# A change to a kernel

A Trainium2 kernel in raw Bass. Each change is traced through the code before it is run; then its result is given, and at the end why.

## The inputs

From the reference program:

~~~python
D_MODEL = 2048
BATCH = 1
SEQ = 256
DEPTH = 1
RMS_EPS = 1e-6
ROPE_THETA = 10000.0
MIX_WIDTH = D_MODEL
HG_WIDTH = MIX_WIDTH // 2
HG_DK = 128
HG_DV = 128
HG_HEADS = HG_WIDTH // HG_DV
HG_CHUNK = 64
NSA_WIDTH = MIX_WIDTH - HG_WIDTH
NSA_DH = 64
NSA_HEADS = NSA_WIDTH // NSA_DH
NSA_KV = 2
NSA_REP = NSA_HEADS // NSA_KV
CMP_LEN = 32
CMP_STRIDE = 16
CMP_HIDDEN = 256
SEL_LEN = 64
SEL_TOP = 16
WINDOW = 512
Q_BLOCK = 128
MEM_LEN = 256
X_HEADS = 4
X_DH = 128
D_FF = ((8 * D_MODEL // 3) + 255) // 256 * 256
IN_SIZES = (HG_HEADS * HG_DK, HG_HEADS * HG_DK, HG_WIDTH, HG_WIDTH,
            NSA_WIDTH,
            NSA_KV * NSA_DH, NSA_KV * NSA_DH,
            NSA_KV * NSA_DH, NSA_KV * NSA_DH,
            NSA_KV * NSA_DH, NSA_KV * NSA_DH,
            NSA_HEADS * 3)
D_IN = sum(IN_SIZES)
kernel_name = "hybrid_hgrn2_nsa_macaron_layer"
~~~

The reference program's inputs, by name, type and shape:

~~~text
x: float32 [1, 256, 2048]
mem: float32 [1, 256, 2048]
positions: int32 [1, 256]
ffn1_norm: float32 [1, 2048]
ffn1_w_gate: float32 [1, 2048, 5632]
ffn1_w_up: float32 [1, 2048, 5632]
ffn1_w_down: float32 [1, 5632, 2048]
mix_norm: float32 [1, 2048]
w_in: float32 [1, 2048, 5936]
hgrn_lb_logits: float32 [2, 1024]
hgrn_out_norm: float32 [1, 1024]
nsa_cmp_pe: float32 [1, 32, 64]
nsa_cmp_k_w1: float32 [1, 2048, 256]
nsa_cmp_k_w2: float32 [1, 256, 64]
nsa_cmp_v_w1: float32 [1, 2048, 256]
nsa_cmp_v_w2: float32 [1, 256, 64]
w_out: float32 [1, 2048, 2048]
xattn_norm: float32 [1, 2048]
mem_norm: float32 [1, 2048]
xattn_wq: float32 [1, 2048, 512]
xattn_wk: float32 [1, 2048, 512]
xattn_wv: float32 [1, 2048, 512]
xattn_wo: float32 [1, 512, 2048]
ffn2_norm: float32 [1, 2048]
ffn2_w_gate: float32 [1, 2048, 5632]
ffn2_w_up: float32 [1, 2048, 5632]
ffn2_w_down: float32 [1, 5632, 2048]
final_norm: float32 [2048]
~~~

## The kernel

This version passes the check below. Parts that the changes do not touch are left out, as marked.

~~~python
from contextlib import ExitStack
import concourse.bass as bass
from concourse import mybir
P = 128
F32 = mybir.dt.float32
F32R = mybir.dt.float32r
I32 = mybir.dt.int32
U8 = mybir.dt.uint8
ALU = mybir.AluOpType
ACT = mybir.ActivationFunctionType
AX_X = mybir.AxisListType.X
D = 2048
SEQ = 256
NT = SEQ // P
MEM = 256
EPS = 1e-6
D_FF = 5632
HG_HEADS, HG_D = 8, 128
HG_W = HG_HEADS * HG_D
NSA_HEADS, NSA_KV, DH = 16, 2, 64
REP = NSA_HEADS // NSA_KV
CMP_LEN, CMP_STRIDE, CMP_HIDDEN = 32, 16, 256
N_CMP = (SEQ - CMP_LEN) // CMP_STRIDE + 1
CPAD = 16
X_HEADS, X_DH = 4, 128
D_IN = 4 * HG_W + NSA_HEADS * DH + 6 * NSA_KV * DH + NSA_HEADS * 3
C_NSA = 4 * HG_W
C_KV = NSA_HEADS * DH
# ... lines 29 to 37 left out
NW = 512
KT_U = 2
SLOTS = 4
KD = D // P
KF = D_FF // P
U_G = KD // KT_U
U_D = KF // KT_U
FF_CHUNKS = D_FF // NW
D_CHUNKS = D // NW
# ... lines 47 to 52 stand in the diff
CMP = -1
MID = ([(g, j) for g in range(5) for j in range(U_G)] + [(5, j) for j in range(6)]
       + [(CMP, j) for j in range(U_G)] + [(5, j) for j in range(6, U_G)]
# ... lines 56 to 72 left out
U_MEMK = U_OUT + U_G * D_CHUNKS
U_XQ = U_MEMK + U_G
U_MEMV = U_XQ + U_G
# ... lines 76 to 82 stand in the diff
GATE2 = -2
XO_GATE = ((0, 0), (0, 1), (1, 0), (1, 1), (2, 0), (2, 1), (GATE2, 0), (GATE2, 1), (3, 0), (3, 1))
assert len(XO_GATE) == U_XOG * D_CHUNKS + 2
U_DN2 = U_GU2 + 2 * U_G * FF_CHUNKS
U_END = U_DN2 + U_D * D_CHUNKS
B_H1 = 0
# ... lines 89 to 93 left out
B_H2 = B_F2N + 4
# ... lines 95 to 98 left out
LEVELS = [1, 2, 4, 8, 16, 32, 64]
CB = 32
N_IN = 5
def layer_program(nc, a, c, out):
    with ExitStack() as ctx:
        def sem(name):
            return ctx.enter_context(nc.semaphore(name))
        arena = ctx.enter_context(nc.sbuf_tensor("arena", [P, 206 * 1024], U8))
        base = (nc.sbuf_base - 206 * 1024 + 63) // 64 * 64
        at = [base]
        def put(name, shape, dt, size=4):
            n = size
            for s in shape[1:]:
                n *= s
# ... lines 113 to 119 stand in the diff
        xt_end = at[0]
        w_raw_at = at[0]
        w_raw = put("w_raw", [P, SLOTS, KT_U, NW], F32)
        w_hi = put("w_hi", [P, SLOTS, KT_U, NW], F32R)
        w_lo = put("w_lo", [P, SLOTS, KT_U, NW], F32R)
# ... lines 125 to 131 stand in the diff
        mem_x = [nc.alloc_sbuf_tensor_at(f"mem_x{i}", [P, NT, NW], F32, offset=keep + 4096 * i) for i in range(2)]
        memt_raw = [nc.alloc_sbuf_tensor_at(f"memt_raw{i}", [P, 4, MEM], F32, offset=keep + 4096 * i) for i in range(2)]
# ... lines 134 to 146 left out
        var = put("var", [P, 6, NT], F32)
        std = put("std", [P, 6, NT], F32)
# ... lines 149 to 154 stand in the diff
        ffT_lo = put("ffT_lo", [P, KF, SEQ], F32R)
        ff_end = at[0]
# ... lines 157 to 183 left out
        gate = place("gate", [P, NT, NSA_HEADS, 3], o2 + 7680)
# ... lines 185 to 225 left out
        psum = ctx.enter_context(nc.psum_tensor("psum", [P, 8, 512], F32))
        pair = [psum[:, 0:2, :], psum[:, 2:4, :]]
        turn = [psum[:, 4:6, :].rearrange("p b (k t) -> p (b k) t", t=SEQ),
                psum[:, 6:8, :].rearrange("p b (k t) -> p (b k) t", t=SEQ)]
        gate2 = psum[:, 6:8, :]
        hturn = [psum[:, 4 + 2 * b:6 + 2 * b, :].rearrange("p b (k t) -> p (b k) t", t=SEQ) for b in range(2)]
# ... lines 232 to 237 stand in the diff
        turn_lo = sem("turn_lo")
        const_loaded = sem("const_loaded")
# ... lines 240 to 244 left out
        mem_sq = sem("mem_sq")
# ... lines 246 to 249 left out
        xs_lo = sem("xs_lo")
        x_loaded = [sem(f"x_loaded{i}") for i in range(4)]
        sq_done = sem("sq_done")
# ... lines 253 to 260 left out
        gate_ready = sem("gate_ready")
        h_ready = sem("h_ready")
        x_ready = sem("x_ready")
# ... lines 264 to 339 left out
        xo_lo = sem("xo_lo")
# ... lines 341 to 347 left out
        fn_loaded = sem("fn_loaded")
        fn_applied = sem("fn_applied")
        out_scaled = sem("out_scaled")
        out_ready = sem("out_ready")
        stored = sem("stored")
# ... lines 353 to 360 stand in the diff
                if not first:
                    sp.wait_ge(w_lo_ready, u - (SLOTS - 1))
                sp.dma_start(w_raw[:, slot, :, 0:src.shape[2]], src).then_inc(w_loaded[slot], 16)
            def load_mem(i):
                sp.dma_start(mem_x[i % 2][:], a["mem"][:, i * NW:(i + 1) * NW].rearrange("(t p) n -> p t n", p=P))\
                  .then_inc(mem_loaded[i % 2], 16)
            def load_memt(i):
                sp.dma_start(memt_raw[i % 2][:], a["memt"][4 * P * i:4 * P * (i + 1), :].rearrange("(k p) t -> p k t", p=P))\
                  .then_inc(memt_loaded[i % 2], 16)
            def load_xt(j):
# ... lines 371 to 413 stand in the diff
                    sp.dma_start(lvl_f32[:], c["lvl_mask"]).then_inc(mask_loaded, 16)
                src = cols(a["cw1"], j, 0, NW) if g == CMP else cols(a["w_in"], j, *IN_GROUPS[g])
                load(U_IN + i, (U_IN + i) % SLOTS, src)
            for i, (n, j) in enumerate(OUT_ORDER):
                u = U_OUT + i
                if i == OUT_NSA + SLOTS:
                    sp.wait_ge(unit_done, U_OUT + OUT_NSA)
# ... lines 421 to 423 left out
            for u0, w in ((U_MEMK, a["wk"]), (U_XQ, a["wq"]), (U_MEMV, a["wv"])):
                for j in range(U_G):
                    if u0 == U_MEMK and j in (0, 2):
                        sp.wait_ge(memt_lo, j // 2 + 1)
                        load_memt(j // 2 + 2)
# ... lines 429 to 440 stand in the diff
                sp.dma_start(out[rows, 0:C_ACT], x[:, t, 0:C_ACT]).then_inc(stored, 16)
                if t == 0:
                    sp.wait_ge(out_scaled, 1)
                    sp.dma_start(out[rows, C_ACT:D - NW], x[:, t, C_ACT:D - NW]).then_inc(stored, 16)
                sp.wait_ge(out_ready, 2 * t + 2)
                sp.dma_start(out[rows, D - NW:], hb[:, t, :]).then_inc(stored, 16)
            sp.wait_ge(stored, 16 * 6)
        @block.scalar
        def _(act):
            chain = [0]
            def link(ins):
                chain[0] += 1
                ins.then_inc(act_step, 1)
                act.wait_ge(act_step, chain[0])
            def split(u, slot, turn_no, first=False):
                act.wait_ge(w_loaded[slot], 16 * turn_no)
                if not first:
                    act.wait_ge(unit_done, u - (SLOTS - 1))
                nc.scalar.activation(w_hi[:, slot], w_raw[:, slot], ACT.Copy).then_inc(w_hi_ready, 1)
# ... lines 460 to 467 left out
            def take(b, pos, dst, kt, scale=None, junk=None):
                act.wait_ge(turned, b + 1)
                if scale is None:
                    nc.scalar.activation(dst[:, kt:kt + 4, :] if isinstance(kt, int) else dst[:, bass.ts(kt[0], 4), :],
                                         turn[pos], ACT.Copy).then_inc(turn_hi, 1)
                    return
                for j in range(4):
                    last = nc.scalar.activation(dst[:, kt + j, :], turn[pos][:, j, :], ACT.Copy,
                                                scale=vec[:, scale + j:scale + j + 1])
                last.then_inc(turn_hi, 1)
# ... lines 478 to 510 left out
            def mem_squares(n):
                act.wait_ge(mem_loaded[n % 2], 16 * (n // 2 + 1))
                for t in range(NT):
                    last = nc.scalar.activation(sg[:, t, :], mem_x[n % 2][:, t, :], ACT.Square,
                                                accum_out=ss[:, N_MEM, t, n:n + 1])
                last.then_inc(mem_sq, 1)
                act.wait_ge(mem_sq, n + 1)
# ... lines 518 to 520 left out
            for j in range(FIRST):
                for k in range(KT_U):
# ... lines 523 to 526 left out
                    kt, last = KT_U * j + k, k == KT_U - 1
                    nc.scalar.activation(xT_hi[:, kt, :], xt_raw[:, kt, :], ACT.Copy,
                                         scale=vec[:, V_F1 + kt:V_F1 + kt + 1]).then_inc(xs_hi if last else first_hi, 1)
                    if j == 0:
                        act.wait_ge(w_loaded[0] if k else w_first, 16)
                    elif k == 0:
                        act.wait_ge(w_loaded[j], 16)
                    nc.scalar.activation(w_hi[:, j, k, :], w_raw[:, j, k, :], ACT.Copy)\
                      .then_inc(w_hi_ready if last else first_hi, 1)
# ... lines 536 to 559 stand in the diff
                                act.wait_ge(x_loaded[X_SQ.index(k)], 16)
                                squares(x, N_F1, X_SQ.index(k))
# ... lines 562 to 584 stand in the diff
                        step(u0 + U_D * n + k)
                        if k == 4:
                            if n == 0:
                                take(b_h + FF_CHUNKS - 1, 0, ffT_hi, KF - 4)
                            elif b_x is not None:
                                take(b_x + n - 1, 0, xT_hi, 4 * (n - 1), s_x + 4 * (n - 1))
# ... lines 591 to 598 stand in the diff
                                act.wait_ge(lb_exp, 1)
                                nc.scalar.activation(lb_w[:, 2:4, :], lb_w[:, 0:2, :], ACT.Exp).then_inc(lb_exp, 1)
# ... lines 601 to 604 left out
                    if b_x is None and n == D_CHUNKS - 1:
                        nc.scalar.activation(std[:, norm, :], rstd[:, N_F2, :], ACT.Sqrt)
                        for t in range(NT):
                            act.wait_ge(fin_ready, t + 1)
                            nc.scalar.activation(sg[:, t, :], x[:, t, n * NW:(n + 1) * NW], ACT.Square,
                                                 accum_out=ss[:, norm, t, n:n + 1]).then_inc(fin_sq, 1)
                            act.wait_ge(fin_var, t + 1)
                            nc.scalar.activation(std[:, norm, t:t + 1], var[:, norm, t:t + 1], ACT.Sqrt).then_inc(fin_std, 1)
                            act.wait_ge(fin_rstd, t + 1)
                            nc.scalar.activation(x[:, t, C_ACT:D - NW], x[:, t, C_ACT:D - NW], ACT.Copy,
                                                 scale=rstd[:, norm, t:t + 1]).then_inc(out_scaled, 1)
                        return
                    act.wait_ge(x_ready, xr + n + 1)
# ... lines 618 to 844 left out
        def _(dve):
            chain = [0]
            def link(ins):
                chain[0] += 1
                ins.then_inc(dve_step, 1)
                dve.wait_ge(dve_step, chain[0])
            def split(u, slot):
                dve.wait_ge(w_hi_ready, u + 1)
                nc.vector.tensor_tensor(w_lo[:, slot], w_raw[:, slot], w_hi[:, slot].bitcast(F32), ALU.subtract)\
                  .then_inc(w_lo_ready, 1)
# ... lines 855 to 873 left out
            def take(b, pos, lo, klo, hi, khi, scale=None):
                dve.wait_ge(turn_hi, b + 1)
                if scale is None:
                    dyn = not isinstance(klo, int)
                    lo_v = lo[:, bass.ts(klo[0], 4), :] if dyn else lo[:, klo:klo + 4, :]
                    hi_v = hi[:, bass.ts(khi[0], 4), :] if dyn else hi[:, khi:khi + 4, :]
                    nc.vector.tensor_tensor(lo_v, turn[pos], hi_v.bitcast(F32), ALU.subtract).then_inc(turn_lo, 1)
                    return
                for j in range(4):
                    last = nc.vector.scalar_tensor_tensor(
                        out=lo[:, klo + j, :], in0=turn[pos][:, j, :], scalar=vec[:, scale + j:scale + j + 1],
                        in1=hi[:, khi + j, :].bitcast(F32), op0=ALU.mult, op1=ALU.subtract)
                last.then_inc(turn_lo, 1)
# ... lines 887 to 919 left out
            def trig_angles():
# ... lines 921 to 933 left out
                nc.vector.tensor_scalar(a2, a2, TWO_PI / 4, None, ALU.add).then_inc(trig_args, 1)
            nc.vector.memset(warm_up[:], 0.0).then_inc(warm_set, 1)
            nc.vector.memset(std[:, N_F1, :], 0.0).then_inc(warm, 1)
            for j in range(FIRST):
                for k in range(KT_U):
                    kt, last = KT_U * j + k, k == KT_U - 1
# ... lines 940 to 943 left out
                    lo = nc.vector.scalar_tensor_tensor(
                        out=xT_lo[:, kt, :], in0=xt_raw[:, kt, :], scalar=vec[:, V_F1 + kt:V_F1 + kt + 1],
                        in1=xT_hi[:, kt, :].bitcast(F32), op0=ALU.mult, op1=ALU.subtract)
                    if last:
                        lo.then_inc(xs_lo, 1)
# ... lines 949 to 951 left out
                    nc.vector.tensor_tensor(w_lo[:, j, k, :], w_raw[:, j, k, :], w_hi[:, j, k, :].bitcast(F32), ALU.subtract)\
                      .then_inc(w_lo_ready if last else first_lo, 1)
# ... lines 954 to 985 stand in the diff
                    last = nc.vector.scalar_tensor_tensor(out=xc, in0=src[:, t, :], scalar=factor, in1=xc,
                                                          op0=ALU.mult, op1=ALU.add)
                last.then_inc(x_ready, 1)
            def ffn_down(u0, b_h, b_x, s_x):
                for n in range(D_CHUNKS):
# ... lines 991 to 1004 left out
                                lower_bound()
                                trig_angles()
# ... lines 1007 to 1018 stand in the diff
            fill(4)
            take(B_MIXN + 3, 0, xT_lo, 12, xT_hi, 12, V_MIX + 12)
# ... lines 1021 to 1025 left out
            for t in range(NT):
                qv = z_n[:, t, 0:C_KV].rearrange("p (h x d) -> p h x d", x=2, d=DH // 2)
                kv = z_n[:, t, C_KV:C_GATE].rearrange("p (a b g x d) -> p a b g x d", a=3, b=2, g=2, x=2)
                for part in range(4):
                    v, n = (qv, NSA_HEADS) if part == 0 else (kv[:, part - 1, 0], NSA_KV)
                    t1, t2 = v[:, :, 0, :], v[:, :, 1, :]
# ... lines 1032 to 1370 left out
        def _(pe):
            def unit(u, slot, hi, khi, lo, klo, dst, width, first, last, by_tile=False):
                if by_tile:
                    pe.wait_ge(first_lo, u + 1)
                else:
                    pe.wait_ge(w_lo_ready, u + 1)
                for kk in range(KT_U):
                    if by_tile and kk:
                        pe.wait_ge(xs_lo, u + 1)
                        pe.wait_ge(w_lo_ready, u + 1)
                    for t in range(NT):
                        ts = slice(t * P, (t + 1) * P)
                        passes = ((hi[:, khi + kk, ts], w_hi), (hi[:, khi + kk, ts], w_lo), (lo[:, klo + kk, ts], w_hi))
                        for n, (act_t, w) in enumerate(passes):
                            mm = nc.tensor.matmul(dst[:, t, 0:width], act_t, w[:, slot, kk, 0:width],
                                                  start=(first and kk == 0 and n == 0),
                                                  stop=(last and kk == KT_U - 1 and n == 2))
                mm.then_inc(unit_done, 1)
            def half_unit(u, k0, dst, t, last):
                if t == 0:
                    pe.wait_ge(w_lo_ready, u + 1)
                ts = slice(t * P, (t + 1) * P)
                for kk in range(KT_U):
                    passes = ((ffT_hi[:, k0 + kk, ts], w_hi), (ffT_hi[:, k0 + kk, ts], w_lo), (ffT_lo[:, k0 + kk, ts], w_hi))
                    for n, (act_t, w) in enumerate(passes):
                        mm = nc.tensor.matmul(dst[:, t, :], act_t, w[:, u % SLOTS, kk, :], start=False,
                                              stop=(last and kk == KT_U - 1 and n == 2))
                if last:
                    mm.then_inc(fin_done, 1)
            def batch(b, pos, src, wait_taken=True):
                if wait_taken:
                    pe.wait_ge(turn_lo, b)
                for j in range(4):
                    for t in range(NT):
                        tr = nc.tensor.transpose(turn[pos][:, j, t * P:(t + 1) * P], src(j, t), ident[:])
                tr.then_inc(turned, 1)
            def x_tiles(n):
                return lambda j, t: x[:, t, (4 * n + j) * P:(4 * n + j + 1) * P]
# ... lines 1409 to 1445 stand in the diff
                        if n == 0 and k == 0:
                            pe.wait_ge(gate_ready, base_c + FF_CHUNKS)
                        if n == 1 and k == 0:
                            pe.wait_ge(h_ready, base_c + FF_CHUNKS)
                        if n >= 2 and k == 0:
                            pe.wait_ge(x_ready, xr + n - 1)
                        if n == 0 and k == U_D - 2:
                            pe.wait_ge(turn_lo, b_h + FF_CHUNKS)
# ... lines 1454 to 1456 left out
                            continue
                        unit(u, u % SLOTS, ffT_hi, 2 * k, ffT_lo, 2 * k, pair[n % 2], NW, k == 0, k == U_D - 1)
# ... lines 1459 to 1465 stand in the diff
            ffn_up(U_GU1, None, B_H1, None, None, 0)
            ffn_down(U_DN1, B_H1, B_MIXN, 0, 0)
            mid = [0]
            def fill(n):
                for _ in range(n):
# ... lines 1471 to 1473 left out
                    if g == CMP:
                        if j == 0:
                            pe.wait_ge(z_ready, 5)
                        pe.wait_ge(w_lo_ready, u + 1)
                        for kk in range(KT_U):
                            for n_, (tok, w) in enumerate(((blk_hi, w_hi), (blk_hi, w_lo), (blk_lo, w_hi))):
                                mm = nc.tensor.matmul(psum[0:66, 0, :], tok[:, 2 * j + kk, :], w[:, u % SLOTS, kk, :],
                                                      start=(j == 0 and kk == 0 and n_ == 0),
                                                      stop=(j == U_G - 1 and kk == KT_U - 1 and n_ == 2))
                        mm.then_inc(unit_done, 1)
# ... lines 1484 to 1840 left out
def constants():
# ... lines 1842 to 1855 left out
    half = DH // 2
# ... lines 1857 to 1866 left out
def kernel(**inputs):
# ... lines 1868 to 1871 left out
    laid = {
        "x": inputs["x"][0], "mem": inputs["mem"][0], "pos": inputs["positions"][0],
        "xt": inputs["x"][0].T, "memt": inputs["mem"][0].T,
# ... lines 1875 to 1888 stand in the diff
        arrays["in_" + name] = np.ascontiguousarray(value)
        given[name] = nc.dram_tensor("in_" + name, arrays["in_" + name].shape,
                                     mybir.dt.from_np(arrays["in_" + name].dtype), kind="ExternalInput").ap()
    for name, value in constants().items():
        arrays["c_" + name] = value
        tables[name] = nc.dram_tensor("c_" + name, value.shape, mybir.dt.from_np(value.dtype),
                                      kind="ExternalInput").ap()
# ... lines 1896 to 1899 left out
~~~

## The check

Each version is built for the chip and then run in the instruction-level simulator with its race detector on. The run must end, and the outputs must be finite and agree with the reference within bounds. A version can fail by a data race, a semaphore race, a deadlock, NaN or inf, wrong values, a read of memory that it has not written, or a refusal by the build. The simulator fills memory that was never written with NaN and refuses most reads of bytes that still belong to an earlier tile. The race detector takes semaphore waits and drains, with what follows from them, as order. Queue order serves between TensorE's matmuls and transposes, except in the row-tile case below; on another engine it does not order a compute instruction's write after an earlier compute instruction's read, whatever the distance. It also counts as data races, when nothing orders them, two engines on one PSUM bank and 32-partition quadrant, reads included; two matmuls from different row tiles of one tiling mode into one bank and quadrant; and two Pool instructions in which different Q7 cores both read or both write the same 16 partitions, the cores being counted from each operand's start partition. A wait on an engine's compute instruction covers its earlier compute instructions. Most reads of SBUF or PSUM bytes last written under another tensor's name are refused, padding included.

## Change 1, to the kernel above

~~~diff
--- before.py
+++ after.py
@@ -47,6 +47,17 @@
 IN_GROUPS = ([(C_NSA + C_KV, NW), (C_NSA + C_KV + NW, D_IN - C_NSA - C_KV - NW),
               (C_NSA, NW), (C_NSA + NW, NW)]
              + [(c, NW) for c in (1024, 1536, 0, 512, 2048, 2560, 3072, 3584)])
+PAIRS = ((12, 13), (14, 15))
+PAIR_AT = (0, 8)
+W_KT = [0] * KD
+for _i, _p in enumerate(PAIR_AT):
+    W_KT[_p], W_KT[_p + 1] = PAIRS[_i]
+_rest = [p for p in range(KD) if p not in PAIR_AT and p - 1 not in PAIR_AT]
+for _kt, _p in enumerate(_rest):
+    W_KT[_p] = _kt
+U_CH = KD
+MID_EV = PAIR_AT[-1] + 1
+TURN_H = 12
 U_GU1 = 0
 U_DN1 = U_GU1 + 2 * U_G * FF_CHUNKS
 U_IN = U_DN1 + U_D * D_CHUNKS
@@ -76,7 +87,9 @@
 U_XO = U_MEMV + U_G
 U_XOG = X_HEADS // KT_U
 MEMT_AT = (7, 9, 15)
+MEM_SQ = ((0, 14), (0, 15), (1, 10), (1, 11))
 X_AT, X_SQ = (6, 8, 9, 10), (5, 7, 9, 11)
+X_BACK = (13, 15, 17, 19)
 WARM = 16
 FIRST = 2
 U_GU2 = U_XO + U_XOG * D_CHUNKS
@@ -113,7 +126,12 @@
             t = nc.alloc_sbuf_tensor_at(name, shape, dt, offset=at[0])
             at[0] += (n + 31) // 32 * 32
             return t
+        x_at = at[0]
         x = put("x", [P, NT, D], F32)
+        t_f32 = nc.alloc_sbuf_tensor_at("t_f32", [P, 3, NW], F32, offset=x_at)
+        t_lo = nc.alloc_sbuf_tensor_at("t_lo", [P, 3, NW], F32R, offset=x_at)
+        t_hi = nc.alloc_sbuf_tensor_at("t_hi", [P, 3, NW], F32R, offset=x_at + 6144)
+        hid_ff = nc.alloc_sbuf_tensor_at("hid_ff", [P, NT, NW], F32, offset=x_at + 12288)
         at_xT = [at[0]]
         xT_hi = put("xT_hi", [P, KD, SEQ], F32R)
         xT_lo = put("xT_lo", [P, KD, SEQ], F32R)
@@ -125,7 +143,12 @@
         ang_at = at[0]
         sg = put("silu_gate", [P, NT, NW], F32)
         hb = put("ff_hidden", [P, NT, NW], F32)
+        comb = nc.alloc_sbuf_tensor_at("comb", [P, 4, NW], F32, offset=ang_at)
+        s_sum = nc.alloc_sbuf_tensor_at("s_sum", [P, 2, 2, NT, P], F32, offset=ang_at + 4096)
         keep = at[0]
+        s_hi = nc.alloc_sbuf_tensor_at("s_hi", [P, 4, 2, P], F32R, offset=keep)
+        s_f32 = nc.alloc_sbuf_tensor_at("s_f32", [P, 4, 2, P], F32, offset=keep + 4096)
+        s_lo = nc.alloc_sbuf_tensor_at("s_lo", [P, 4, 2, P], F32R, offset=keep + 4096)
         kxT = put("kxT", [P, X_HEADS, MEM], F32)
         vx = put("vx", [P, MEM // P, X_HEADS * X_DH], F32)
         fnorm = nc.alloc_sbuf_tensor_at("final_norm_rows", [P, D], F32, offset=keep)
@@ -149,6 +172,7 @@
         rstd = put("rstd", [P, 6, NT], F32)
         lb_w = put("lb_w", [P, 5, HG_HEADS], F32)
         w2 = put("w2", [P, 2, 2, DH], F32)
+        taken_mark = put("taken_mark", [P, 1], F32)
         at[0] = (at[0] - w_raw_at + 511) // 512 * 512 + w_raw_at
         ff = at[0]
         ffT_hi = put("ffT_hi", [P, KF, SEQ], F32R)
@@ -232,6 +256,18 @@
         w_loaded = [sem(f"w_loaded{i}") for i in range(SLOTS)]
         w_hi_ready = sem("w_hi_ready")
         w_lo_ready = sem("w_lo_ready")
+        t1_ready = sem("t1_ready")
+        t2_ready = sem("t2_ready")
+        t_ready = sem("t_ready")
+        t_hi_ready = sem("t_hi_ready")
+        t_lo_ready = sem("t_lo_ready")
+        s_f32_ready = sem("s_f32_ready")
+        s_hi_ready = sem("s_hi_ready")
+        s_lo_ready = sem("s_lo_ready")
+        p1_copied = sem("p1_copied")
+        combined = sem("combined")
+        c_taken = sem("c_taken")
+        x_saved = sem("x_saved")
         unit_done = sem("unit_done")
         turned = sem("turned")
         turn_hi = sem("turn_hi")
@@ -353,8 +389,9 @@
         block = ctx.enter_context(nc.Block())
         def cols(w, j, c0, width):
             return w[KT_U * P * j:KT_U * P * (j + 1), c0:c0 + width].rearrange("(k p) n -> p k n", p=P)
-        def dyn_cols(w, j, chunk):
-            return w[KT_U * P * j:KT_U * P * (j + 1), bass.ts(chunk, NW)].rearrange("(k p) n -> p k n", p=P)
+        def both(w, kt, chunk):
+            return w[P * kt:P * (kt + 1), bass.ts(chunk, 2 * NW)].rearrange("p (g n) -> p g n", n=NW)
+        x_save = nc.dram_tensor("x_save", (SEQ, D), F32, kind="Internal").ap()
         @block.sync
         def _(sp):
             def load(u, slot, src, first=False):
@@ -371,43 +408,56 @@
                 sp.dma_start(xt_raw[:, KT_U * j:KT_U * j + KT_U, :],
                              a["xt"][KT_U * P * j:KT_U * P * (j + 1), :].rearrange("(k p) t -> p k t", p=P))\
                   .then_inc(xt_loaded[j], 16)
-            def gate_up(u0, wg, wu, k0):
+            def gate_up(u0, w, k0):
                 for k in range(k0, 2 * U_G):
-                    w, j = (wg, wu)[k // U_G], k % U_G
+                    c0, j = k // U_G * NW, k % U_G
                     u = u0 + k
                     if u == 0:
                         for i in range(KT_U):
                             sp.dma_start(xt_raw[:, i, :], a["xt"][P * i:P * (i + 1), :]).then_inc(xt_first[i], 16)
-                            sp.dma_start(w_raw[:, 0, i, :], wg[P * i:P * (i + 1), 0:NW])\
+                            sp.dma_start(w_raw[:, 0, i, :], w[P * i:P * (i + 1), 0:NW])\
                               .then_inc(w_loaded[0] if i else w_first, 16)
                     elif u < U_G:
                         load_xt(u)
                     if u:
-                        load(u, u % SLOTS, cols(w, j, 0, NW), first=u < SLOTS)
+                        load(u, u % SLOTS, cols(w, j, c0, NW), first=u < SLOTS)
                     if not k0 and k in X_AT:
                         n = X_AT.index(k)
                         sp.dma_start(x[:, :, n * NW:(n + 1) * NW],
                                      a["x"][:, n * NW:(n + 1) * NW].rearrange("(t p) n -> p t n", p=P))\
                           .then_inc(x_loaded[n], 16)
                 with sp.Fori(1, FF_CHUNKS) as ch:
-                    for k, w in enumerate((wg, wu)):
-                        for j in range(U_G):
-                            kk = U_G * k + j
-                            load(u0 + 2 * U_G * ch + kk, (u0 + kk) % SLOTS, dyn_cols(w, j, ch))
-            def down(u0, w):
+                    for p in range(U_CH):
+                        load(u0 + U_CH * ch + p, (u0 + p) % SLOTS, both(w, W_KT[p], ch))
+            def down(u0, w, b_h, src):
                 for n in range(D_CHUNKS):
                     for j in range(U_D):
                         u = u0 + U_D * n + j
-                        if u == U_DN1:
+                        if n == 0 and j in X_BACK:
+                            i = X_BACK.index(j)
+                            if i == 0:
+                                sp.wait_ge(unit_done, u0)
+                                sp.wait_ge(turned, b_h + FF_CHUNKS)
+                                if u0 == U_DN2:
+                                    sp.wait_ge(x_saved, 16)
+                            sp.dma_start(x[:, :, i * NW:(i + 1) * NW],
+                                         src[:, i * NW:(i + 1) * NW].rearrange("(t p) n -> p t n", p=P))\
+                              .then_inc(x_loaded[i], 16)
+                        if u == U_DN1 + 10:
+                            sp.wait_ge(unit_done, U_DN1)
                             load_mem(0)
                             load_mem(1)
-                        if u in (U_DN1 + 20, U_DN1 + 21):
-                            sp.wait_ge(mem_sq, u - U_DN1 - 19)
-                            load_mem(u - U_DN1 - 18)
+                        if u in (U_DN1 + 26, U_DN1 + 27):
+                            sp.wait_ge(mem_sq, u - U_DN1 - 25)
+                            load_mem(u - U_DN1 - 24)
+                        if u == U_DN2 + 22:
+                            sp.wait_ge(unit_done, U_DN2)
+                            sp.dma_start(fnorm[:], a["fn"].rearrange("(o n) -> o n", o=1).broadcast_to([P, D]))\
+                              .then_inc(fn_loaded, 16)
                         load(u, u % SLOTS, cols(w, j, n * NW, NW))
             sp.dma_start(vec[:], a["vec"]).then_inc(vec_loaded, 16)
-            gate_up(U_GU1, a["g1"], a["u1"], 0)
-            down(U_DN1, a["d1"])
+            gate_up(U_GU1, a["gu1"], 0)
+            down(U_DN1, a["d1"], B_H1, a["x"])
             for i, (g, j) in enumerate(MID):
                 if i == 2 * U_G:
                     sp.wait_ge(z_ready, 1)
@@ -429,12 +479,9 @@
                     load(u0 + j, (u0 + j) % SLOTS, cols(w, j, 0, NW))
             for i, (n, j) in enumerate(XO_GATE):
                 u = U_XO + i
-                load(u, u % SLOTS, cols(a["g2"], j, 0, NW) if n == GATE2 else cols(a["wo"], j, n * NW, NW))
-            gate_up(U_GU2, a["g2"], a["u2"], 2)
-            sp.wait_ge(xo_lo, 2)
-            sp.dma_start(fnorm[:], a["fn"].rearrange("(o n) -> o n", o=1).broadcast_to([P, D]))\
-              .then_inc(fn_loaded, 16)
-            down(U_DN2, a["d2"])
+                load(u, u % SLOTS, cols(a["gu2"], j, 0, NW) if n == GATE2 else cols(a["wo"], j, n * NW, NW))
+            gate_up(U_GU2, a["gu2"], 2)
+            down(U_DN2, a["d2"], B_H2, x_save)
             for t in range(NT):
                 rows = slice(t * P, (t + 1) * P)
                 sp.wait_ge(out_ready, 2 * t + 1)
@@ -536,24 +583,42 @@
             for j in range(FIRST, SLOTS):
                 split_x(j)
                 split(j, j, 1, first=True)
+            def split_ahead(u0, ch, p, wide, opening=False):
+                u, slot = u0 + U_CH * ch + p + SLOTS, (u0 + p) % SLOTS
+                turn_no = (u0 + p) // SLOTS + 2 + U_CH // SLOTS * ch
+                q = (p + SLOTS) % U_CH
+                i = PAIR_AT.index(q) if q in PAIR_AT else PAIR_AT.index(q - 1) if q - 1 in PAIR_AT else None
+                if not wide or i is None:
+                    split(u, slot, turn_no)
+                    return
+                n_pair = (2 * (FF_CHUNKS - 1) if u0 else 0) + 2 * ch + (-1 if p + SLOTS < U_CH else 1) + i
+                if q in PAIR_AT:
+                    act.wait_ge(t1_ready, n_pair)
+                    split(u, slot, turn_no)
+                    return
+                split(u, slot, turn_no)
+                act.wait_ge(t_ready, n_pair)
+                nc.scalar.activation(t_hi[:], t_f32[:], ACT.Copy).then_inc(t_hi_ready, 1)
             def ffn_up(u0, norm, b_h, b_x3, s_x3, base_c, base_x):
-                def body(ch, first):
-                    for k in range(2 if first and base_c else 0, 2 * U_G):
-                        u = u0 + 2 * U_G * ch + k
-                        if first and k == 4 and b_x3 is not None:
+                base_p = FF_CHUNKS - 1 if u0 else 0
+                def opening():
+                    for k in range(2 if base_c else 0, 2 * U_G):
+                        if k == 4 and b_x3 is not None:
                             take(b_x3, 0, xT_hi, 12, s_x3 + 12)
-                        if first and not base_c and k < U_G - SLOTS:
+                        if not base_c and k < U_G - SLOTS:
                             split_x(SLOTS + k)
-                        split(u + SLOTS, (u0 + k) % SLOTS, (u0 + k) // SLOTS + 2 + (2 * U_G // SLOTS) * ch)
-                        if k == 4 and not first:
-                            take(b_h - 1 + ch, 0, ffT_hi, (ch - 1,))
-                        if first and base_c and k in (2, 3, 5):
+                        split_ahead(u0, 0, k, k + SLOTS >= U_CH, True)
+                        if k == 9:
+                            act.wait_ge(s_f32_ready, 1 + (u0 > 0))
+                            nc.scalar.activation(s_hi[:], s_f32[:], ACT.Copy).then_inc(s_hi_ready, 1)
+                        if base_c and k in (2, 3, 5):
                             n = D_CHUNKS - 1 if k == 5 else k - 1
                             act.wait_ge(x_ready, base_x + n + 1)
                             squares(x, norm, n)
                             if k == 5:
+                                act.dma_start(x_save.rearrange("(t p) n -> p t n", p=P), x[:]).then_inc(x_saved, 16)
                                 root(norm)
-                        if first and not base_c:
+                        if not base_c:
                             if k == 10:
                                 act.dma_start(ident[:], c["ident"]).then_inc(ident_loaded, 16)
                             if k in X_SQ:
@@ -562,23 +627,34 @@
                             if k == 12:
                                 root(norm)
                                 act.wait_ge(rstd_ready, norm + 1)
-                        if k == (U_G - 1 if base_c or not first else U_G + 5):
-                            act.wait_ge(unit_done, u0 + 2 * U_G * ch + U_G)
-                            if first:
-                                if base_c:
-                                    act.wait_ge(h_ready, base_c)
-                            else:
-                                act.wait_ge(h_ready, base_c + ch)
-                            if first and base_c:
+                        if k == (U_G - 1 if base_c else U_G + 5):
+                            act.wait_ge(unit_done, u0 + U_G)
+                            if base_c:
+                                act.wait_ge(h_ready, base_c)
                                 act.wait_ge(rstd_ready, norm + 1)
-                            src = gate2 if first and base_c else pair[0]
+                            src = gate2 if base_c else pair[0]
                             for t in range(NT):
                                 last = nc.scalar.activation(sg[:, t, :], src[:, t, :], ACT.Silu,
                                                             scale=rstd[:, norm, t:t + 1])
                             last.then_inc(gate_ready, 1)
-                body(0, True)
-                with act.Fori(1, FF_CHUNKS) as ch:
+                def body(ch, ending):
+                    for p in range(U_CH):
+                        split_ahead(u0, ch, p, not (ending and p + SLOTS >= U_CH))
+                        if p == MID_EV:
+                            act.wait_ge(unit_done, u0 + U_CH * ch + MID_EV + 1)
+                            act.wait_ge(h_ready, base_c + ch)
+                            nc.scalar.activation(comb[:, 0, :], psum[:, 4, :], ACT.Copy).then_inc(p1_copied, 1)
+                        if p == TURN_H + 1:
+                            take(b_h - 1 + ch, 0, ffT_hi, (ch - 1,))
+                    for t in range(NT):
+                        act.wait_ge(c_taken, 2 * base_c + 2 * ch + t + 1)
+                        last = nc.scalar.activation(comb[:, 2 * t, :], comb[:, 2 * t, :], ACT.Silu,
+                                                    scale=rstd[:, norm, t:t + 1])
+                    last.then_inc(gate_ready, 1)
+                opening()
+                with act.Fori(1, FF_CHUNKS - 1) as ch:
                     body(ch, False)
+                body(FF_CHUNKS - 1, True)
             def ffn_down(u0, norm, b_h, b_x, s_x, xr):
                 for n in range(D_CHUNKS):
                     for k in range(U_D):
@@ -591,8 +667,8 @@
                         if b_x is not None:
                             if n == 1 and k < 8:
                                 load_table(k)
-                            if (n, k) in ((0, 8), (0, 9), (1, 8), (1, 9)):
-                                mem_squares(2 * n + k - 8)
+                            if (n, k) in MEM_SQ:
+                                mem_squares(MEM_SQ.index((n, k)))
                             if (n, k) == (1, 14):
                                 root(N_MEM)
                             if (n, k) == (2, 10):
@@ -954,32 +1030,110 @@
             for j in range(FIRST, SLOTS):
                 split_x(j)
                 split(j, j)
+            def split_ahead(u0, ch, p, wide, opening=False):
+                u, slot = u0 + U_CH * ch + p + SLOTS, (u0 + p) % SLOTS
+                turn_no = (u0 + p) // SLOTS + 2 + U_CH // SLOTS * ch
+                q = (p + SLOTS) % U_CH
+                i = PAIR_AT.index(q) if q in PAIR_AT else PAIR_AT.index(q - 1) if q - 1 in PAIR_AT else None
+                if not wide or i is None:
+                    split(u, slot)
+                    return
+                n_pair = (2 * (FF_CHUNKS - 1) if u0 else 0) + 2 * ch + (-1 if p + SLOTS < U_CH else 1) + i
+                if q not in PAIR_AT:
+                    split(u, slot)
+                    dve.wait_ge(t_hi_ready, n_pair)
+                    nc.vector.tensor_tensor(t_lo[:], t_f32[:], t_hi[:].bitcast(F32), ALU.subtract).then_inc(t_lo_ready, 1)
+                    return
+                next_slot = (slot + 1) % SLOTS
+                b11, b12, b21, b22 = (w_raw[:, x_, g, :] for x_ in (slot, next_slot) for g in range(2))
+                t3, t2, t4 = (t_f32[:, n, :] for n in range(3))
+                if not opening:
+                    dve.wait_ge(unit_done, u0 + U_CH * ch + PAIR_AT[i - 1] + 2)
+                dve.wait_ge(w_loaded[slot], 16 * turn_no)
+                dve.wait_ge(w_loaded[next_slot], 16 * ((u0 + p + 1) // SLOTS + 2 + U_CH // SLOTS * ch))
+                nc.vector.tensor_tensor(t3, b22, b12, ALU.subtract)
+                nc.vector.tensor_tensor(b12, b12, b11, ALU.subtract).then_inc(t1_ready, 1)
+                dve.wait_ge(t1_ready, n_pair)
+                nc.vector.tensor_tensor(t2, b22, b12, ALU.subtract).then_inc(t2_ready, 1)
+                dve.wait_ge(t2_ready, n_pair)
+                nc.vector.tensor_tensor(t4, b21, t2, ALU.subtract).then_inc(t_ready, 1)
+                split(u, slot)
+            def token_forms(nth):
+                if nth == 0:
+                    dve.wait_ge(xs_lo, U_G)
+                x4 = [w[:, PAIRS[0][0]:PAIRS[0][0] + 4, :].bitcast(F32) for w in (xT_hi, xT_lo)]
+                link(nc.vector.tensor_tensor(s_sum[:].rearrange("p i k t s -> p (i k) (t s)"), *x4, ALU.add))
+                a11, a21, a12, a22 = (s_sum[:, :, k, t, :] for k in range(2) for t in range(NT))
+                s1, s2, s3, s4 = (s_f32[:, n] for n in range(4))
+                link(nc.vector.tensor_tensor(s1, a21, a22, ALU.add))
+                nc.vector.tensor_tensor(s3, a11, a21, ALU.subtract)
+                link(nc.vector.tensor_tensor(s2, s1, a11, ALU.subtract))
+                nc.vector.tensor_tensor(s4, a12, s2, ALU.subtract).then_inc(s_f32_ready, 1)
             def ffn_up(u0, norm, b_h, b_x3, s_x3, base_c, sq):
-                def body(ch, first):
-                    for k in range(2 if first and base_c else 0, 2 * U_G):
-                        u = u0 + 2 * U_G * ch + k
-                        if first and k == 4 and b_x3 is not None:
+                nth = 1 if u0 else 0
+                base_e = 3 * (FF_CHUNKS - 1) * nth
+                def products(out, up, gate):
+                    for t in range(NT):
+                        last = nc.vector.scalar_tensor_tensor(
+                            out=out[:, t, :], in0=up(t), scalar=rstd[:, norm, t:t + 1],
+                            in1=gate(t), op0=ALU.mult, op1=ALU.mult)
+                    return last
+                def opening():
+                    for k in range(2 if base_c else 0, 2 * U_G):
+                        if k == 4 and b_x3 is not None:
                             take(b_x3, 0, xT_lo, 12, xT_hi, 12, s_x3 + 12)
-                        if first and not base_c and k < U_G - SLOTS:
+                        if not base_c and k < U_G - SLOTS:
                             split_x(SLOTS + k)
-                        split(u + SLOTS, (u0 + k) % SLOTS)
-                        if first and k == (5 if base_c else 12):
+                        if k == U_CH - SLOTS:
+                            dve.wait_ge(sq_done, sq)
+                            if base_c:
+                                dve.wait_ge(x_saved, 16)
+                        split_ahead(u0, 0, k, k + SLOTS >= U_CH, True)
+                        if k == 8:
+                            token_forms(nth)
+                        if k == 10:
+                            dve.wait_ge(s_hi_ready, nth + 1)
+                            nc.vector.tensor_tensor(s_lo[:], s_f32[:], s_hi[:].bitcast(F32), ALU.subtract)\
+                              .then_inc(s_lo_ready, 1)
+                        if k == (5 if base_c else 12):
                             variance(norm, sq)
                             inverse(norm)
-                        if k == 4 and not first:
+                    dve.wait_ge(unit_done, u0 + U_CH)
+                    dve.wait_ge(gate_ready, base_c + 1)
+                    if b_h:
+                        dve.wait_ge(turned, b_h)
+                    last = products(hid_ff, lambda t: pair[1][:, t, :], lambda t: sg[:, t, :])
+                    last.then_inc(h_ready, 1)
+                    nc.vector.memset(taken_mark[:], 0.0).then_inc(c_taken, 2)
+                def body(ch, ending):
+                    for p in range(U_CH):
+                        split_ahead(u0, ch, p, not (ending and p + SLOTS >= U_CH))
+                        if p == MID_EV:
+                            dve.wait_ge(unit_done, u0 + U_CH * ch + MID_EV + 1)
+                            dve.wait_ge(p1_copied, (FF_CHUNKS - 1) * nth + ch)
+                            nc.vector.tensor_tensor(comb[:, 2, :], psum[:, 5, :], comb[:, 0, :], ALU.add).then_inc(combined, 1)
+                        if p == MID_EV + 1:
+                            dve.wait_ge(combined, base_e + 3 * ch - 2)
+                            nc.vector.tensor_tensor(comb[:, 1:3, :], psum[:, 6:8, :],
+                                                    comb[:, 2, :].unsqueeze(1).broadcast_to([P, 2, NW]), ALU.add)\
+                              .then_inc(combined, 1)
+                        if p == MID_EV + 2:
+                            dve.wait_ge(combined, base_e + 3 * ch - 1)
+                            nc.vector.tensor_tensor(comb[:, 3, :], psum[:, 6, :], comb[:, 2, :], ALU.add).then_inc(combined, 1)
+                        if p == TURN_H + 1:
                             take(b_h - 1 + ch, 0, ffT_lo, (ch - 1,), ffT_hi, (ch - 1,))
-                    dve.wait_ge(unit_done, u + 1)
+                    dve.wait_ge(unit_done, u0 + U_CH * ch + U_CH)
+                    for t in range(NT):
+                        c2 = comb[:, 2 * t:2 * t + 2, :]
+                        nc.vector.tensor_tensor(c2, psum[:, 2 * t:2 * t + 2, :], c2, ALU.add).then_inc(c_taken, 1)
                     dve.wait_ge(gate_ready, base_c + 1 + ch)
-                    if not first or b_h:
-                        dve.wait_ge(turned, b_h + ch)
-                    for t in range(NT):
-                        last = nc.vector.scalar_tensor_tensor(
-                            out=hb[:, t, :], in0=pair[1][:, t, :], scalar=rstd[:, norm, t:t + 1],
-                            in1=sg[:, t, :], op0=ALU.mult, op1=ALU.mult)
+                    dve.wait_ge(turned, b_h + ch)
+                    last = products(hid_ff, lambda t: comb[:, 2 * t + 1, :], lambda t: comb[:, 2 * t, :])
                     last.then_inc(h_ready, 1)
-                body(0, True)
-                with dve.Fori(1, FF_CHUNKS) as ch:
+                opening()
+                with dve.Fori(1, FF_CHUNKS - 1) as ch:
                     body(ch, False)
+                body(FF_CHUNKS - 1, True)
             def residual(src, n, factor):
                 for t in range(NT):
                     xc = x[:, t, n * NW:(n + 1) * NW]
@@ -1007,12 +1161,14 @@
                     if b_x is None and n == D_CHUNKS - 1:
                         dve.wait_ge(sq_done, 20 - 1)
                         dve.wait_ge(fn_loaded, 16)
+                        dve.wait_ge(x_loaded[n], 48)
                         for t in range(NT):
                             nc.vector.tensor_tensor(x[:, t, 0:D - NW], x[:, t, 0:D - NW], fnorm[:, 0:D - NW], ALU.mult)\
                               .then_inc(fn_applied, 1)
                     if b_x is None and n == D_CHUNKS - 1:
                         return
                     dve.wait_ge(unit_done, u0 + U_D * (n + 1))
+                    dve.wait_ge(x_loaded[n], 32 if u0 == U_DN1 else 48)
                     residual(pair[n % 2], n, 0.5)
             ffn_up(U_GU1, N_F1, B_H1, None, None, 0, 4)
             ffn_down(U_DN1, B_H1, B_MIXN, V_MIX)
@@ -1409,37 +1565,85 @@
             pe.wait_ge(warm_set, 1)
             for i in range(WARM):
                 nc.tensor.matmul(turn[1][:, 3, P:SEQ], warm_up[:], warm_up[:], start=True, stop=True)
+            def product(bank, form_hi, form_lo, m_hi, m_lo, first, last):
+                for n, (act_t, w) in enumerate(((form_hi, m_hi), (form_hi, m_lo), (form_lo, m_hi))):
+                    mm = nc.tensor.matmul(psum[:, bank, :], act_t, w, start=(first and n == 0), stop=(last and n == 2))
+                return mm
+            def tokens(kt, t):
+                return xT_hi[:, kt, t * P:(t + 1) * P], xT_lo[:, kt, t * P:(t + 1) * P]
+            def both_unit(u, slot, kt, opens, last):
+                pe.wait_ge(w_lo_ready, u + 1)
+                for t in range(NT):
+                    for g in range(2):
+                        mm = product(2 * t + g, *tokens(kt, t), w_hi[:, slot, g, :], w_lo[:, slot, g, :],
+                                     opens and 2 * t + g == 3, last)
+                mm.then_inc(unit_done, 1)
+            def pair_units(u, slot, i, n_pair, taken):
+                ka, kb = PAIRS[i]
+                nxt = (slot + 1) % SLOTS
+                first, last = i == 0, i == len(PAIRS) - 1
+                def form(n):
+                    return s_hi[:, n, i, :], s_lo[:, n, i, :]
+                def half(sl, g):
+                    return w_hi[:, sl, g, :], w_lo[:, sl, g, :]
+                def made(n):
+                    return t_hi[:, n, :], t_lo[:, n, :]
+                pe.wait_ge(w_lo_ready, u + 1)
+                product(4, *tokens(ka, 0), *half(slot, 0), first, last)
+                product(6, *form(0), *half(slot, 1), first, last)
+                pe.wait_ge(t_lo_ready, n_pair)
+                product(7, *form(2), *made(0), first, last)
+                product(5, *form(1), *made(1), first, last).then_inc(unit_done, 1)
+                pe.wait_ge(w_lo_ready, u + 2)
+                if first:
+                    pe.wait_ge(c_taken, taken - 1)
+                product(0, *tokens(kb, 0), *half(nxt, 0), first, False)
+                product(1, *form(3), *half(nxt, 1), first, False)
+                if first:
+                    pe.wait_ge(c_taken, taken)
+                product(2, *tokens(kb, 1), *made(2), first, False).then_inc(unit_done, 1)
             def ffn_up(u0, b_x, b_h, b_x3, free_b, base_c):
-                def body(ch, first):
-                    for k in range(2 if first and base_c else 0, 2 * U_G):
+                nth = 1 if u0 else 0
+                def opening():
+                    for k in range(2 if base_c else 0, 2 * U_G):
                         g, j = k // U_G, k % U_G
-                        if first and FIRST <= k < U_G and b_x is None:
+                        if FIRST <= k < U_G and b_x is None:
                             pe.wait_ge(xs_lo, j + 1)
-                        if first and g == 0 and j % 2 == 0:
+                        if g == 0 and j % 2 == 0:
                             if b_x is not None:
                                 pe.wait_ge(turn_lo, b_x + j // 2 + 1)
-                        if not first:
-                            if k == 0:
-                                pe.wait_ge(gate_ready, base_c + ch)
-                            if k == U_G:
-                                pe.wait_ge(h_ready, base_c + ch)
-                        elif b_x is not None and k == U_G:
+                        if b_x is not None and k == U_G:
                             pe.wait_ge(*free_b)
                         elif k == 2 * U_G - 1:
                             pe.wait_ge(ident_loaded, 16)
-                        unit(u0 + 2 * U_G * ch + k, (u0 + k) % SLOTS, xT_hi, 2 * j, xT_lo, 2 * j,
-                             gate2 if first and base_c and g == 0 else pair[g], NW, j == 0, j == U_G - 1,
-                             by_tile=first and not base_c and k < FIRST)
-                        if k == 3:
-                            if not first:
-                                pe.wait_ge(h_ready, base_c + ch)
-                                batch(b_h - 1 + ch, 0, lambda j, t: hb[:, t, j * P:(j + 1) * P], False)
-                            elif b_x3 is not None:
-                                pe.wait_ge(x_ready, 12)
-                                batch(b_x3, 0, x_tiles(3))
-                body(0, True)
+                        unit(u0 + k, (u0 + k) % SLOTS, xT_hi, 2 * j, xT_lo, 2 * j,
+                             gate2 if base_c and g == 0 else pair[g], NW, j == 0, j == U_G - 1,
+                             by_tile=not base_c and k < FIRST)
+                        if k == 3 and b_x3 is not None:
+                            pe.wait_ge(x_ready, 12)
+                            batch(b_x3, 0, x_tiles(3))
+                    pe.wait_ge(s_lo_ready, nth + 1)
+                    pe.wait_ge(gate_ready, base_c + 1)
+                    if b_h:
+                        pe.wait_ge(turn_lo, b_h)
+                def body(ch):
+                    for p in range(U_CH):
+                        u, slot = u0 + U_CH * ch + p, (u0 + p) % SLOTS
+                        if p in PAIR_AT:
+                            i = PAIR_AT.index(p)
+                            pair_units(u, slot, i, 2 * (FF_CHUNKS - 1) * nth + 2 * ch - 1 + i, 2 * base_c + 2 * ch)
+                        elif p - 1 not in PAIR_AT:
+                            both_unit(u, slot, W_KT[p], p == PAIR_AT[0] + 2, p == U_CH - 1)
+                        if p == TURN_H:
+                            pe.wait_ge(p1_copied, (FF_CHUNKS - 1) * nth + ch)
+                            pe.wait_ge(combined, 3 * (FF_CHUNKS - 1) * nth + 3 * ch - 2)
+                            pe.wait_ge(h_ready, base_c + ch)
+                            batch(b_h - 1 + ch, 0, lambda j, t: hid_ff[:, t, j * P:(j + 1) * P], False)
+                    pe.wait_ge(combined, 3 * (FF_CHUNKS - 1) * nth + 3 * ch)
+                    pe.wait_ge(turn_lo, b_h + ch)
+                opening()
                 with pe.Fori(1, FF_CHUNKS) as ch:
-                    body(ch, False)
+                    body(ch)
             def ffn_down(u0, b_h, b_x, base_c, xr):
                 for n in range(D_CHUNKS):
                     for k in range(U_D):
@@ -1459,7 +1663,7 @@
                         if k == 3:
                             if n == 0:
                                 pe.wait_ge(h_ready, base_c + FF_CHUNKS)
-                                batch(b_h + FF_CHUNKS - 1, 0, lambda j, t: hb[:, t, j * P:(j + 1) * P])
+                                batch(b_h + FF_CHUNKS - 1, 0, lambda j, t: hid_ff[:, t, j * P:(j + 1) * P])
                             elif b_x is not None:
                                 pe.wait_ge(x_ready, xr + n)
                                 batch(b_x + n - 1, 0, x_tiles(n - 1))
@@ -1875,14 +2079,15 @@
         "vec": np.concatenate([inputs[name].reshape(-1, P) for name in (
             "ffn1_norm", "mix_norm", "xattn_norm", "mem_norm", "ffn2_norm", "hgrn_lb_logits", "nsa_cmp_pe",
             "hgrn_out_norm")]).T,
-        "g1": inputs["ffn1_w_gate"][0], "u1": inputs["ffn1_w_up"][0],
+        "gu1": np.stack([inputs[f"ffn1_w_{w}"][0].reshape(D, FF_CHUNKS, NW) for w in ("gate", "up")], 2).reshape(D, -1),
         "d1": inputs["ffn1_w_down"][0], "w_in": inputs["w_in"][0],
         "cw1": np.concatenate([inputs["nsa_cmp_k_w1"][0], inputs["nsa_cmp_v_w1"][0]], axis=1),
         "kw2": inputs["nsa_cmp_k_w2"][0], "vw2": inputs["nsa_cmp_v_w2"][0],
         "w_out": inputs["w_out"][0],
         "wq": inputs["xattn_wq"][0], "wk": inputs["xattn_wk"][0], "wv": inputs["xattn_wv"][0],
-        "wo": inputs["xattn_wo"][0], "g2": inputs["ffn2_w_gate"][0],
-        "u2": inputs["ffn2_w_up"][0], "d2": inputs["ffn2_w_down"][0], "fn": inputs["final_norm"],
+        "wo": inputs["xattn_wo"][0],
+        "gu2": np.stack([inputs[f"ffn2_w_{w}"][0].reshape(D, FF_CHUNKS, NW) for w in ("gate", "up")], 2).reshape(D, -1),
+        "d2": inputs["ffn2_w_down"][0], "fn": inputs["final_norm"],
     }
     arrays, given, tables = {}, {}, {}
     for name, value in laid.items():
~~~

### Trace

1. Hunks in order.
- Constants: `PAIRS`, `PAIR_AT`, `W_KT`, `U_CH`=16, `MID_EV`=9, `TURN_H`=12, `MEM_SQ`, `X_BACK`.
- Aliases on x: `t_f32`/`t_lo` bytes 0-6143, `t_hi` 6144-12287, `hid_ff` 12288-16383.
- Aliases on sg+hb: `comb` and `s_sum`. On keep: `s_hi`, `s_f32`/`s_lo`. New `taken_mark`.
- Twelve semaphores, `t1_ready` to `x_saved`.
- SP: one contraction tile with gate and up per unit, x reloads, moved mem and fnorm loads, DRAM `x_save`.
- ACT: `split_ahead`, bank 4 copy, Silu in place on `comb`, save of x.
- DVE: seven-product weight and token forms, `comb` sums, `c_taken`.
- PE: `pair_units`, `both_unit`, banks 0-7.
- Host: `gu1`, `gu2` interleaved.

2. Algebra. `W_KT` gives p=0,1 → 12,13; p=8,9 → 14,15; the others 0..11. DVE makes T3=B22-B12, T1=B12-B11 (over B12), T2=B22-T1, and t4=B21-T2. Banks: 4=A11·B11, 5=S2·T2, 6=S1·T1, 7=S3·T3, 0=A12·B21, 1=S4·B22, 2=A22·t4. Then comb0=P1, comb2=P1+P6, comb1=P5+comb2, comb2=P7+comb2, comb3=P5+comb2. Final sums are C11, C12, C21 (t4 carries the minus sign) and C22. `a11, a21, a12, a22` unpack k outer, t inner, as named. The values are right.

3. Start flags. Banks 0, 1, 2 open at p=1, and bank 3 at p=2 through `opens and 2 * t + g == 3`. Banks 4-7 open at p=0 and close at p=8. Each chunk adds 16 to `unit_done`, the pair units giving two. This closes.

4. Pair counters. Opening p=12: n_pair=0+1+0=1; PE at ch=1, i=0 waits 2-1=1. Chunk ch at p=4 gives 2ch, and PE i=1 waits 2ch. The last chunk (10) makes no pair at p=12, so the total is 20=2·10, the second FFN's base. Does DVE stall on `w_loaded[next_slot]`? That load needs only `w_lo_ready` up to unit u-3, already split. ACT waits `t1_ready`, which DVE gives before its own `split`. No cycle.

5. PSUM reuse. `c_taken` reaches 2 after the opening; chunk 1 waits 1, then 2. Ten chunks add 20, giving 22=2·11. Banks 4 and 5 are rewritten by the batch at p=12 after `p1_copied` and the first `combined`. Banks 6 and 7 are rewritten in the next chunk after `combined` 3ch. The readers ACT/bank 4 and DVE/bank 5 are on different banks. No collision here.

6. x bytes. DVE waits `sq_done`, and in the second FFN `x_saved`, before `t_f32` is written at k=12. SP reloads only after `unit_done >= u0` and `turned >= b_h+11`, so PE has finished with `t_hi`, `t_lo` and `hid_ff`. `x_loaded[n]` goes 16, 32, 48, matching the residual waits. x is read under its own name after the DMA. This closes.

7. Is `token_forms` in the second FFN reading `xT_lo` from DVE's own take at k=4 without order? At k=8 DVE has waited for the split of unit 12, whose ACT half waited `unit_done` through unit 8. PE waited `turn_lo` at unit 6. The order follows transitively. The later sums use `link`.

8. Now the weight forms on DVE:
`nc.vector.tensor_tensor(t3, b22, b12, ALU.subtract)`
`nc.vector.tensor_tensor(b12, b12, b11, ALU.subtract).then_inc(t1_ready, 1)`
At opening p=12 of FFN 1, slot=0: the first reads `w_raw[:, 0, 1, :]`, and the next writes those same 2048 bytes. Is there anything between them? The `w_loaded` waits stand before both. The first carries no increment, and `dve.wait_ge(t1_ready, n_pair)` comes after the write. The check says that queue order outside TensorE does not order a write after an earlier read, whatever the distance. No drain and no other engine intervenes.
The Trainium skill's page on VectorE says the start-to-start drain gap is not a visibility fence; it measures stale read-after-write, not this direction. So the rule of the check decides, and by it the pair is unordered. The second instruction reading and writing b12 itself is one instruction and is not the issue.

9. Is T2 safe after T1? `t1_ready` is waited, and t4 likewise follows `t2_ready`. The overwrite of `t_f32` by the next pair waits `unit_done` for the earlier pair (p=4: unit 1; p=12: unit 9), and PE had waited `t_lo_ready`. These are ordered; only the b12 overwrite lacks its wait.

10. `comb` in a middle chunk: comb3 is written at p=11 and read by the t=1 `c2` sum. At p=12 the DVE wait on its own `t1_ready` covers the p=11 write. In the last chunk p=12 has `wide` False, so only `split` runs. Its `w_hi_ready` wait leads to PE units whose splits were issued at or before p=11, and `split_ahead(p=11)` precedes the comb3 write. `take` waits `turn_hi`, which rests on `combined` 3ch-2 only. Final `unit_done` rests on unit 15, split before comb3. So `dve` reads comb3 with no wait that covers its write. Four splits and a take lie between, so hardware staleness is unlikely, but by semaphores alone this is a second, later unordered pair.

11. Other places. `comb[:, 2, :]` is rewritten at p=9 after `p1_copied`, which ACT gives after `h_ready` of the previous chunk; ordered. `s_sum` under `comb` is ordered by the `s_f32_ready`/`s_hi_ready` exchange. mem loads to keep wait `unit_done >= U_DN1`, after PE's last use of `s_hi`/`s_lo`. fnorm waits for `U_DN2`. ACT's squares into sg at (0, 14) follow PE's `h_ready` wait. All close.

12. Weighing. Values, counters, banks and aliases hold. The fault met first is the T1 overwrite of `b12` straight after the T3 read, on every schedule and at the first pair; the comb3 read in the last chunk ranks behind it. The forecast is a data race reported in `w_raw` during the opening of the first FFN. The remaining doubt is whether the detector really reports this adjacent same-engine pair.

Verdict before the run: it fails with a data race (chance of passing: 33 in 100).

### Result

The version failed with a data race.

~~~text
RaceCondition: Single-core race (core 0)
READ(comb_61) without proper synchronization with prior op WRITE(comb_61) which is DVE instruction #383, but this READ is only synchronized with DVE instructions through #382.
Prior Instruction I-3585 : DVE TensorTensor wait:S[combined]>=29 out=[dt.float32@comb_61_set+1536:[[2048, 128], [1, 512]]] in=[dt.float32@psum_set+3072:[[4096, 128], [1, 512]], dt.float32@comb_61_set+1024:[[2048, 128], [1, 512]]] op=AluOpType.add  update:S[combined]++1
Current Instruction I-3598 : DVE TensorTensor out=[dt.float32@comb_61_set+1024:[[2048, 128], [1, 1024]]] in=[dt.float32@psum_set+1024:[[4096, 128], [1, 1024]], dt.float32@comb_61_set+1024:[[2048, 128], [1, 1024]]] op=AluOpType.add  update:S[c_taken]++1
~~~

## Trying a fix

Step 10 found it: the `comb` sum waiting `combined` >= 29 (3 * 10 - 1, last chunk of the first FFN) writes `comb[:, 3, :]` as DVE #383. The t=1 `c2` sum reads that row, ordered only through #382. It needs a wait for `combined` at `base_e + 3 * ch`.

~~~diff
--- before.py
+++ after.py
@@ -1124,4 +1124,5 @@
                             take(b_h - 1 + ch, 0, ffT_lo, (ch - 1,), ffT_hi, (ch - 1,))
                     dve.wait_ge(unit_done, u0 + U_CH * ch + U_CH)
+                    dve.wait_ge(combined, base_e + 3 * ch)
                     for t in range(NT):
                         c2 = comb[:, 2 * t:2 * t + 2, :]
~~~

Each chunk adds three to `combined`, so the new wait counts exactly the write of `comb[:, 3, :]`: 30 in chunk 10 of the first FFN, 60 at the end of the second. The write stands earlier on DVE and depends on nothing after the wait, so no deadlock arises. The next increment is ordered after the wait. What remains is a hidden later fault, with the `b12` overwrite of step 8 still unguarded, though no message named it. Chance of passing: 77 in 100.

The patched version passed the check.

The pass confirms that the wait on `combined` at `base_e + 3 * ch` orders the comb3 read; it was not run on a chip. The patch cures the fault and gives up no part of the change. In chunks 1 to 9 the wait adds no order, because the `t1_ready` wait at p=12 already covers the write. The pass also shows that no report comes for the `b12` overwrite, which the patch leaves alone.

## Why change 1 failed

The deciding rule comes from the check, and the message applies it: a read on DVE of what DVE wrote needs a wait or a drain that covers the write. Before the change no read of `comb` stood here: the hidden product took its tiles from `pair[1]` and `sg`, written by PE and ACT, behind `unit_done` and `gate_ready`.

On a chip, the Trainium skill's VectorE page measures stale same-engine reads between consecutive ops and says one intervening DVE op removes them. Harm is therefore unlikely here (not run), although that page says AWS's compiler still wants a semaphore.

The trace in hindsight. The verdict, a data race, was right, but its leading cause was wrong. Step 12's "a data race reported in `w_raw` during the opening of the first FFN" is false: the message names `comb`, in the last chunk of that FFN. Step 10 decided it: it found the comb3 read, the `wide` False branch and the split at p=11, and step 12 then ranked it second. Step 12, "on every schedule and at the first pair", is false as a prediction: no report came at the first pairs, and the patched version passes with both `b12` lines kept. Why the checker accepts that in-place overwrite is not shown by the code. Step 9, "only the b12 overwrite lacks its wait", is false too: the comb3 read lacked one. The recounts hold: 20 pairs, `c_taken` 22, units 1 and 9. The pass settles the alias, bank and counter doubts for the simulator only.

To carry over. When the last trip of a loop is peeled with some work switched off, list the waits that the skipped work carried, and check that each later same-engine read outside TensorE is still ordered after its write. A wait on the writer or on a later compute instruction of its engine serves, directly or through other engines, and so does a drain.
